# A change to a kernel

A Trainium2 kernel in Tile. Each change is traced through the code before it is run; then its result is given, and at the end why.

## The inputs

From the reference program:

~~~python
D_MODEL = 1024
BATCH = 1
SEQ = 4096
DEPTH = 1
N_META = 16
LRU_WIDTH = 1024
LRU_HEADS = 8
LRU_BLOCK = LRU_WIDTH // LRU_HEADS
CONV_WIDTH = 4
LRU_C = 8.0
RET_HEADS = 8
RET_QK_DIM = 64
RET_V_DIM = 128
RET_QK_WIDTH = RET_HEADS * RET_QK_DIM
RET_WIDTH = RET_HEADS * RET_V_DIM
CHUNK = 128
ROPE_BASE = 10000.0
MIX_WIDTH = LRU_WIDTH + RET_WIDTH
SPLIT_SIZES = (LRU_WIDTH, LRU_WIDTH, RET_QK_WIDTH, RET_QK_WIDTH, RET_WIDTH, RET_WIDTH)
IN_WIDTH = sum(SPLIT_SIZES)
EPS = 1e-6
kernel_name = 'hymba_style_rglru_retention_hybrid'
_first_inputs = setup_inputs
_narrow_inputs = setup_inputs
~~~

The reference program's inputs, by name, type and shape:

~~~text
x: float32 [1, 4096, 1024]
meta_tokens: float32 [16, 1024]
norm_gain: float32 [1, 1024]
w_in: float32 [1, 1024, 5120]
conv_w: float32 [1, 4, 1024]
conv_b: float32 [1, 1024]
w_rg: float32 [1, 8, 128, 128]
b_rg: float32 [1, 1024]
w_ig: float32 [1, 8, 128, 128]
b_ig: float32 [1, 1024]
lru_lambda: float32 [1, 1024]
ret_norm_gain: float32 [1, 1024]
w_out: float32 [1, 2048, 1024]
final_norm_gain: float32 [1024]
~~~

## The kernel

This version passes the check below. Parts that the changes do not touch are left out, as marked.

~~~python
import math
from contextlib import ExitStack
import numpy as np
import concourse.bass as bass
import concourse.tile as tile
from concourse import mybir
from concourse._compat import with_exitstack
F32 = mybir.dt.float32
F32R = mybir.dt.float32r
AF = mybir.ActivationFunctionType
ALU = mybir.AluOpType
PSUM = bass.MemoryType.PSUM
DRAM = bass.MemoryType.DRAM
P = 128
D = 1024
KT = D // P
SEQ = 4096
NM = 16
NT = SEQ // P
HEADS = 8
QK = 64
VD = 128
EPS = 1e-6
LW = 1024
TB = 512
NBIG = 28
@with_exitstack
def hybrid_kernel(ctx: ExitStack, tc: tile.TileContext, xa, x, meta, w_in, w_out,
                  w_rg, w_ig, vecs, fgain, trig, trigm, mask, dec, ident, out):
    nc = tc.nc
    store = nc.sync
    cpool = ctx.enter_context(tc.tile_pool(name="const", bufs=1))
    big = ctx.enter_context(tc.tile_pool(name="big", bufs=NBIG))
    raws = ctx.enter_context(tc.tile_pool(name="raws", bufs=6))
    dpool = ctx.enter_context(tc.tile_pool(name="dpool", bufs=1, space=DRAM))
    psp = ctx.enter_context(tc.tile_pool(name="psp", bufs=2, space=PSUM))
    acd = ctx.enter_context(ExitStack())
    mp = acd.enter_context(tc.tile_pool(name="mp", bufs=2))
    ydram = [dpool.tile([P, 8, P], F32, name=f"ydram{n}") for n in range(NT)]
    yret = [[dpool.tile([P, 4, P], F32, name=f"yret{n}_{ph}") for ph in range(2)] for n in range(NT)]
    def const(shape, name, src=None, dtype=F32):
        t = cpool.tile(shape, dtype, name=name)
        if src is not None:
            nc.sync.dma_start(out=t, in_=src)
        return t
    vec = const([P, 10, 8], "vec", vecs)
    gain = vec[:, 0, :]
    pm_half = const([P, 8], "pm_half")
    nc.vector.memset(pm_half, -0.5)
    rstd = const([P, NT + 1], "rstd")
    ssum = const([P, NT + 1], "ssum")
    state = const([P, 2, VD], "state")
    es = const([P, NT, 2], "es")
    er = const([P, NT], "er")
    carry = const([P, 4], "carry")
    hist = const([P, 4, 3], "hist")
    hb = const([P, 2, 8], "hb")
    wsc = const([P, 16], "wsc")
    c4 = const([P, 8], "c4")
    cm2 = const([P, 8], "cm2")
    def rsqrt_mean(dst, src, np_, cols, scale):
        nc.gpsimd.tensor_scalar(dst, src, scale, EPS, op0=ALU.mult, op1=ALU.add)
        nc.gpsimd.tensor_tensor(dst, dst, pm_half[:np_, :cols], op=ALU.pow)
    def channel_constants():
        nc.vector.tensor_scalar(hb, vec[:, 2:4, :], 0.5, None, op0=ALU.mult)
# ... lines 66 to 68 left out
        tmp = {}
        for nm in ("ee", "nabs", "z", "zp", "w", "w2", "acc", "ml", "sp"):
            tmp[nm] = const([P, 8], "lam_" + nm)
        ee, nabs, z, zp, w, w2, acc, ml, sp = tmp.values()
        nc.vector.memset(ee, math.e)
        nc.scalar.activation(nabs, lam, AF.Abs)
        nc.vector.tensor_scalar(nabs, nabs, -1.0, None, op0=ALU.mult)
        nc.gpsimd.tensor_tensor(z, ee, nabs, op=ALU.pow)
        nc.vector.tensor_scalar(zp, z, 2.0, None, op0=ALU.add)
        nc.vector.reciprocal(zp, zp)
        nc.vector.tensor_tensor(w, z, zp, op=ALU.mult)
        nc.vector.tensor_tensor(w2, w, w, op=ALU.mult)
        nc.vector.memset(acc, 1.0 / 19.0)
        for n in range(17, 0, -2):
            nc.vector.tensor_tensor(acc, acc, w2, op=ALU.mult)
            nc.vector.tensor_scalar(acc, acc, 1.0 / n, None, op0=ALU.add)
        nc.vector.tensor_tensor(acc, acc, w, op=ALU.mult)
        nc.vector.tensor_scalar(ml, lam, -1.0, 0.0, op0=ALU.mult, op1=ALU.max)
        nc.vector.scalar_tensor_tensor(sp, acc, 2.0, ml, op0=ALU.mult, op1=ALU.add)
        nc.vector.tensor_scalar(c4, sp, 2.0, None, op0=ALU.mult)
        nc.vector.tensor_scalar(cm2, sp, -4.0, None, op0=ALU.mult)
    hi_op = [None]
    def split(src, hi, lo, scale=None):
        if scale is None:
            hi_op[0] = nc.scalar.activation(hi, src, AF.Identity)
            return nc.vector.tensor_tensor(lo, src, hi.bitcast(F32), op=ALU.subtract)
        else:
            nc.scalar.activation(hi, src, AF.Identity, scale=scale)
            nc.vector.scalar_tensor_tensor(lo, src, scale, hi.bitcast(F32),
                                           op0=ALU.mult, op1=ALU.subtract)
    def mm3(ps, a, b, start, stop):
        (ah, al), (bh, bl) = a, b
        nc.tensor.matmul(ps, ah, bh, start=start, stop=False)
        nc.tensor.matmul(ps, ah, bl, start=False, stop=False)
        nc.tensor.matmul(ps, al, bh, start=False, stop=stop)
    w_lru = w_in.rearrange("(k p) c -> p k c", p=P)
    idf = None
    def lru_weight(ph, b, kind, fast):
        c0 = kind * LW + (4 * ph + b) * P
        raw = raws.tile([P, KT, P], F32, tag="raw", name="lraw")
        lloads.append(nc.sync.dma_start(out=raw, in_=w_lru[:, :, c0:c0 + P]))
        hi = big.tile([P, KT, P], F32R, tag="b", name="lwh")
        lo = big.tile([P, KT, P], F32R, tag="b", name="lwl")
        if fast:
            for k in range(KT):
                split(raw[:, k], hi[:, k], lo[:, k], scale=gain[:, k:k + 1])
        else:
            nc.gpsimd.tensor_tensor(raw, raw, gain.unsqueeze(2).to_broadcast([P, KT, P]), op=ALU.mult)
            split(raw, hi, lo)
        return hi, lo
    def gate_weight(ph):
        raw = raws.tile([P, 2, 4, P], F32, tag="raw", name="graw")
        nc.sync.dma_start(out=raw[:, 0], in_=w_rg[4 * ph:4 * ph + 4].rearrange("h i j -> i h j"))
        nc.sync.dma_start(out=raw[:, 1], in_=w_ig[4 * ph:4 * ph + 4].rearrange("h i j -> i h j"))
        hi = big.tile([P, 2, 4, P], F32R, tag="b", name="gwh")
        lo = big.tile([P, 2, 4, P], F32R, tag="b", name="gwl")
        split(raw, hi, lo)
        return hi, lo
    rws, rxs = {}, {}
    xloads = []
    lloads = []
    def ret_w(ph, kind, k2):
        if (ph, kind, k2) not in rws:
            raw = raws.tile([P, 2, 512], F32, tag="raw", name="cwraw")
            if kind == 0:
                for s in range(2):
                    c0 = 2048 + 512 * s + 256 * ph
                    nc.sync.dma_start(out=raw[:, :, s * 256:(s + 1) * 256],
                                      in_=w_lru[:, 2 * k2:2 * k2 + 2, c0:c0 + 256])
            else:
                c0 = 2048 + 1024 * kind + 512 * ph
                nc.sync.dma_start(out=raw, in_=w_lru[:, 2 * k2:2 * k2 + 2, c0:c0 + 512])
            hi = big.tile([P, 2, 512], F32R, tag="b", name="cwh")
            lo = big.tile([P, 2, 512], F32R, tag="b", name="cwl")
            for k in range(2):
                split(raw[:, k], hi[:, k], lo[:, k], scale=gain[:, 2 * k2 + k:2 * k2 + k + 1])
            rws[ph, kind, k2] = (hi, lo)
        return rws[ph, kind, k2]
    def ret_x(ph, n):
        if (ph, n) not in rxs:
            if n < 0:
                raw = raws.tile([P, KT, NM], F32, tag="raw", name="mraw")
                nc.sync.dma_start(out=raw, in_=xa[:, :, 0:NM])
                xm = big.tile([P, KT, P], F32R, tag="b", name="xm")
                nc.gpsimd.memset(xm.bitcast(F32), 0.0)
                split(raw, xm[:, :, 0:NM], xm[:, :, 32:32 + NM])
                rxs[ph, n] = xm
            else:
                i = next(j for j, tt in enumerate(ttiles) if n in tt[2])
                o = (n - ttiles[i][2][0]) * P + (NM if i == 0 else 0)
                parts = []
                for s, nm in enumerate(("xhi", "xlo")):
                    t = big.tile([P, KT, P], F32R, tag="b", name=nm)
                    nc.sync.dma_start(out=t.bitcast(F32), in_=xsd[i][s][:, :, o:o + P])
                    parts.append(t)
                rxs[ph, n] = tuple(parts)
        return rxs[ph, n]
    wst = [[[dpool.tile([P, 2, 512], F32, name=f"wst{h}_{i}_{g}") for g in range(2)] for i in range(8)]
           for h in range(2)]
    hdram = [dpool.tile([P, D], F32, name=f"hdram{n}") for n in range(NT)]
    def stage_w(h, k):
        r = []
        for kk in (k, k + 4):
            t = raws.tile([P, 2, 512], F32, tag="raw", name="sraw")
            r0 = (8 * h + kk) * P
            nc.sync.dma_start(out=t, in_=w_out[r0:r0 + P, :].rearrange("p (c d) -> p c d", c=2))
            nc.scalar.activation(t, t, AF.Identity, scale=wsc[:, 8 * h + kk:8 * h + kk + 1])
            r.append(t)
        (b11, b12), (b21, b22) = [(t[:, 0], t[:, 1]) for t in r]
        def put(i, src):
            store.dma_start(out=wst[h][i][k // 2][:, k % 2, :], in_=src)
# ... lines 180 to 183 left out
        put(5, b11)
        nc.vector.tensor_tensor(b12, b22, b12, op=ALU.subtract)
        put(7, b12)
        nc.vector.tensor_tensor(b22, b22, b11, op=ALU.subtract)
        put(6, b22)
        nc.vector.tensor_tensor(b21, b21, b22, op=ALU.subtract)
        put(4, b21)
    wo = {}
    xwp = osp = gb = None
    chain = []
    def load(out_, in_):
        with ExitStack() as st:
            if chain:
                st.enter_context(tc.issue_after(chain.pop().ins))
            chain.append(nc.sync.dma_start(out=out_, in_=in_))
    ORDER = ((1, 0), (6, 1), (7, 2), (5, 3), (2, 0), (4, 2), (3, 3))
    def out_w(h, i, g):
        if (h, i, g) not in wo:
            raw = raws.tile([P, 2, 512], F32, tag="raw", name="oraw")
            load(raw, wst[h][i][g])
            pool = xwp if i in (3, 4) or (i, g) == (2, 1) else big
            hi = pool.tile([P, 2, 512], F32R, tag="b", name="owh")
            lo = pool.tile([P, 2, 512], F32R, tag="b", name="owl")
            split(raw, hi, lo)
            wo[h, i, g] = (hi, lo)
        return wo[h, i, g]
    class Unit:
        def __init__(self, h, n0, n1):
            self.h, self.n, self.y, self.hi, self.raw = h, (n0, n1), {}, {}, None
        def load(self):
            self.raw = []
            for n in self.n:
                t = raws.tile([P, 2, 4, P], F32, tag="raw", name="yraw")
                if self.h == 0:
                    load(t, ydram[n].rearrange("p (g k) t -> p g k t", g=2))
                else:
                    for ph in range(2):
                        load(t[:, ph], yret[n][ph])
                self.raw.append(t)
        def operand(self, i):
            if self.raw is None:
                self.load()
            (a11, a12), (a21, a22) = [(t[:, 0], t[:, 1]) for t in self.raw]
            if i == 6:
                if osp is None:
                    self.s1 = mp.tile([P, 4, P], F32, tag="mm", name="s1", bufs=4)
                else:
                    self.s1 = osp.tile([P, 4, P], F32, name="s1")
                nc.vector.tensor_tensor(self.s1, a21, a22, op=ALU.add)
                nc.vector.tensor_tensor(a21, a11, a21, op=ALU.subtract)
                nc.vector.tensor_tensor(a11, self.s1, a11, op=ALU.subtract)
            elif i == 3:
                nc.vector.tensor_tensor(a12, a12, a11, op=ALU.subtract)
            src = {1: a11, 6: a11, 7: a21, 5: getattr(self, "s1", None), 2: a12, 4: a22, 3: a12}[i]
            t = big.tile([P, 2, 4, P], F32R, tag="b", name="yop")
            self.y[i] = t
            lo = split(src, t[:, 0], t[:, 1])
            self.hi[i] = hi_op[0]
            return lo
    def residual(u):
        u.r = []
        for n in u.n:
            t = raws.tile([P, D], F32, tag="raw", name="xres")
            load(t, hdram[n])
            u.r.append(t)
    def late_unit(u):
        return u.h == 1 and u.n[1] == NT - 1
    def product(u, i, b):
        if i == 1:
            u.g = [psp.tile([P, 512], F32, tag=t, name=f"o{t}") for t in "abcd"]
        if i == 7:
            u.x = [osp.tile([P, D], F32, name=f"h{j}") for j in range(2)]
            if late_unit(u):
                residual(u)
        yt, ps = u.y[i], u.g[b]
        more = i in (2, 3, 4)
        for k in range(4):
            hi, lo = out_w(u.h, i, k // 2)
            ah, al = yt[:, 0, k, :], yt[:, 1, k, :]
            bh, bl = hi[:, k % 2], lo[:, k % 2]
            nc.tensor.matmul(ps, ah, bh, start=k == 0 and not more, stop=False, skip_group_check=more)
            nc.tensor.matmul(ps, ah, bl, start=False, stop=False, skip_group_check=more)
            mm = nc.tensor.matmul(ps, al, bh, start=False, stop=k == 3, skip_group_check=more)
        return mm
    def combine(u, i):
        g = u.g
        if i == 1:
            u.u = osp.tile([P, 512], F32, name="u2")
            nc.scalar.copy(out=u.u, in_=g[0])
            return
        if i == 6:
            return nc.vector.tensor_tensor(u.u, u.u, g[1], op=ALU.add)
        x0, x1 = u.x
        if i == 7:
            return nc.vector.tensor_tensor(x1[:, 512:], u.u, g[2], op=ALU.add)
        add = lambda o, p, q: nc.vector.tensor_tensor(o, p, q, op=ALU.add)
        if i == 5:
            return add(x1[:, 512:], x1[:, 512:], g[3])
        if late_unit(u):
            r0, r1 = u.r
            if i == 2:
                add(r0[:, 512:], r0[:, 512:], u.u)
                add(r1[:, :512], r1[:, :512], u.u)
                add(x1[:, 512:], r1[:, 512:], x1[:, 512:])
                op = add(x0[:, :512], r0[:, :512], g[0])
                square(u, 1, 1, g[0])
                square(u, 0, 0, g[0])
                return op
            if i == 4:
                op = add(x1[:, :512], r1[:, :512], g[2])
                finished(u, 1, g[2])
            else:
                op = add(x0[:, 512:], r0[:, 512:], g[3])
                finished(u, 0, g[3])
            return op
        if i == 2:
            return nc.scalar.copy(out=x0[:, :512], in_=g[0])
        if i == 4:
            op = add(x1[:, :512], u.u, g[2])
            finished(u, 1, g[2])
        else:
            op = add(x0[:, 512:], u.u, g[3])
            finished(u, 0, g[3])
        return op
    ending = []
    def finished(u, j, sq):
        t, n = u.x[j], u.n[j]
        if u.h == 0:
            nc.gpsimd.dma_start(out=hdram[n], in_=t, accum_op=ALU.add)
            return
        if late_unit(u):
            square(u, j, 1 - j, sq)
            root(t, n)
        else:
            nc.gpsimd.dma_start(out=t, in_=hdram[n], accum_op=ALU.add)
            adding.append((u, j, sq))
    adding = []
    def square(u, j, c, sq):
        n = u.n[j]
        nc.scalar.activation(sq, u.x[j][:, 512 * c:512 * c + 512], AF.Square, accum_out=es[:, n, c:c + 1])
    def root(t, n):
        nc.gpsimd.tensor_scalar(er[:, n:n + 1], es[:, n, 0:1], es[:, n, 1:2], D * EPS,
                                op0=ALU.add, op1=ALU.add)
        nc.gpsimd.tensor_tensor(er[:, n:n + 1], er[:, n:n + 1], pm_half[:, 0:1], op=ALU.pow)
        ending.append((t, n))
    def added(mark, keep=0):
        while len(adding) > keep:
            u, j, sq = adding.pop(0)
            with tc.issue_after(mark.ins):
                for c in range(2):
                    square(u, j, c, sq)
            root(u.x[j], u.n[j])
    def end():
        while ending:
            t, n = ending.pop(0)
            parts = 2 if n >= NT - 2 else 1
            for c in range(parts):
                cols = slice(c * D // parts, (c + 1) * D // parts)
                nc.vector.scalar_tensor_tensor(t[:, cols], t[:, cols], er[:, n:n + 1], gb[:, cols],
                                               op0=ALU.mult, op1=ALU.mult)
                (nc.gpsimd if parts == 1 else nc.sync).dma_start(out=out[n * P:(n + 1) * P, cols], in_=t[:, cols])
    steps = []
    for h in range(2):
        for grp in [(0, 2)] + [(2 * v,) for v in range(2, 16)]:
            us = [Unit(h, n, n + 1) for n in grp]
            steps += [(u, i, b) for i, b in ORDER for u in us]
    def sweep():
        ready = 0
        for s, (u, i, b) in enumerate(steps):
            while ready < (8 if s < 4 else min(len(steps), max(10, s + 9))):
                v, j, _ = steps[ready]
                if j not in v.y:
                    sp = v.operand(j)
                ready += 1
            if s == 4:
                for j, _ in ORDER:
                    for g in range(2):
                        out_w(0, j, g)
            mm = product(u, i, b)
            if s == 3:
                yield mm, sp
                for v, j, _ in steps[:3]:
                    combine(v, j)
            if s >= 3:
                op = combine(u, i)
            if i == 7 or (i, u.n[0]) == (1, 4):
                added(u.hi[i], 2 if i == 1 else 0)
            if i in ((6, 5) if u.n[0] == 4 else (4,)):
                with tc.issue_after(op.ins):
                    end()
            if u.h == 0 and u.n[1] == NT - 1:
                for g in range(2):
                    out_w(1, i, g)
        end()
    bounds = [0, NM + 2 * P] + [NM + 4 * P + TB * i for i in range(8)]
    ttiles = []
    for i in range(len(bounds) - 1):
        lo_, hi_ = bounds[i], bounds[i + 1]
        ttiles.append((lo_, hi_ - lo_, list(range(max(0, (lo_ - NM) // P), (hi_ - NM) // P))))
    xsd = [[dpool.tile([P, KT, tt[1]], F32, name=f"xs{i}_{s}") for s in range(2)]
           for i, tt in enumerate(ttiles)]
    rrow = [dpool.tile([1, TB], F32, name=f"rrow{i}") for i in range(len(ttiles))]
    with ExitStack() as ab:
        tp = ab.enter_context(tc.tile_pool(name="ab_t", bufs=1))
        def stats_tile(n):
            xn = raws.tile([P, D], F32, tag="raw", name="xn")
            if n < 0:
                nc.sync.dma_start(out=xn[:NM], in_=meta)
                nc.scalar.activation(xn[:NM], xn[:NM], AF.Square, accum_out=ssum[:NM, NT:NT + 1])
                rsqrt_mean(rstd[:NM, NT:NT + 1], ssum[:NM, NT:NT + 1], NM, 1, 1.0 / D)
                nc.gpsimd.tensor_copy(out=rstd[32:32 + NM, NT:NT + 1], in_=rstd[:NM, NT:NT + 1])
            else:
                nc.sync.dma_start(out=xn, in_=x[n * P:(n + 1) * P, :])
                nc.scalar.activation(xn, xn, AF.Square, accum_out=ssum[:, n:n + 1])
                rsqrt_mean(rstd[:, n:n + 1], ssum[:, n:n + 1], P, 1, 1.0 / D)
        def stats(i):
            t0, T, tiles = ttiles[i]
            if i == 0:
                stats_tile(-1)
            for n in tiles:
                stats_tile(n)
            if i > 0:
                store.dma_start(out=rrow[i][0, :T].rearrange("(n p) -> p n", p=P),
                                in_=rstd[:, tiles[0]:tiles[-1] + 1])
        def load_rb(ph, i):
            t0, T, tiles = ttiles[i]
            rb = mp.tile([P, TB], F32, tag="rb", name="rb", bufs=2)
            if ph == 0 and i == 0:
                pr = psp.tile([P, TB], F32, tag="c", name="pr")
                nc.tensor.matmul(pr[:, 0:NM], rstd[:NM, NT:NT + 1].to_broadcast([NM, P]), idf[:NM, :NM],
                                 start=True, stop=True)
                for j, n in enumerate(tiles):
                    nc.tensor.matmul(pr[:, NM + j * P:NM + (j + 1) * P],
                                     rstd[:, n:n + 1].to_broadcast([P, P]), idf, start=True, stop=True)
                nc.vector.tensor_copy(out=rb[:, :T], in_=pr[:, :T])
                store.dma_start(out=rrow[i][:, :T], in_=rb[0:1, :T])
            else:
                nc.sync.dma_start(out=rb[:, :T],
                                  in_=rrow[i][:, :T].partition_broadcast(P).rearrange("a b c -> a (b c)"))
            return rb
        def load_x(ph, i, k2):
            t0, T, tiles = ttiles[i]
            kk = slice(2 * k2, 2 * k2 + 2)
            if ph == 1 and i > 1:
                parts = []
                for s, nm in enumerate(("xhi", "xlo")):
                    t = big.tile([P, 2, TB], F32R, tag="b", name=nm)
                    nc.sync.dma_start(out=t[:, :, :T].bitcast(F32), in_=xsd[i][s][:, kk, :])
                    parts.append(t)
                return parts
            raw = raws.tile([P, 2, TB], F32, tag="raw", name="xraw")
            xloads.append(nc.sync.dma_start(out=raw[:, :, :T], in_=xa[:, 2 * k2:2 * k2 + 2, t0:t0 + T]))
            hi = big.tile([P, 2, TB], F32R, tag="b", name="xhi")
            lo = big.tile([P, 2, TB], F32R, tag="b", name="xlo")
            if ph == 0 and i == 0 and k2 >= 2:
                nc.scalar.activation(hi[:, :, :T], raw[:, :, :T], AF.Identity)
                nc.gpsimd.tensor_tensor(lo[:, :, :T], raw[:, :, :T], hi[:, :, :T].bitcast(F32), op=ALU.subtract)
            else:
                split(raw[:, :, :T], hi[:, :, :T], lo[:, :, :T])
            return hi, lo
        def keep_x(i, parts):
            with tc.issue_after(lloads[-1].ins):
                for k2, pair in enumerate(parts):
                    for s, t in enumerate(pair):
                        store.dma_start(out=xsd[i][s][:, 2 * k2:2 * k2 + 2, :], in_=t[:, :, :ttiles[i][1]].bitcast(F32))
        def proj(ps, wt, parts, T):
            whi, wlo = wt
            for k in range(KT):
                hi, lo = parts[k // 2]
                mm3(ps[:, :T], (whi[:, k, :], wlo[:, k, :]), (hi[:, k % 2, :T], lo[:, k % 2, :T]),
                    k == 0, k == KT - 1)
        def block_front(ph, i, b, px, rb, T):
            ch = 4 * ph + b
            xl = mp.tile([P, 3 + TB], F32, tag="xlb", name="xlb", bufs=2)
            if i == 0:
                nc.vector.memset(xl[:, 0:3], 0.0)
            else:
                nc.vector.tensor_copy(out=xl[:, 0:3], in_=hist[:, b, :])
            nc.vector.tensor_tensor(xl[:, 3:3 + T], px[:, :T], rb[:, :T], op=ALU.mult)
            nc.vector.tensor_copy(out=hist[:, b, :], in_=xl[:, T:T + 3])
            xc = mp.tile([P, TB], F32, tag="xc", name="xc", bufs=2)
            head = nc.scalar.activation(xc[:, :T], xl[:, 3:3 + T], AF.Identity,
                                 bias=vec[:, 1, ch:ch + 1], scale=vec[:, 9, ch:ch + 1])
            for j in range(3):
                conv = nc.vector.scalar_tensor_tensor(xc[:, :T], xl[:, j:j + T], vec[:, 6 + j, ch:ch + 1],
                                               xc[:, :T], op0=ALU.mult, op1=ALU.add)
            xch = mp.tile([P, TB], F32R, tag="xch", name="xch", bufs=2)
            xcl = mp.tile([P, TB], F32R, tag="xcl", name="xcl", bufs=2)
            split(xc[:, :T], xch[:, :T], xcl[:, :T])
            return xc, xch, xcl, conv, head
        def block_back(ph, gw, st, T):
            b, xc, xch, xcl, pg, rb = st
            ch = 4 * ph + b
            ps = []
            for g in range(2):
                pgt = psp.tile([P, TB], F32, tag="cd"[g], name="pgt")
                mm3(pgt[:, :T], (gw[0][:, g, b, :], gw[1][:, g, b, :]), (xch[:, :T], xcl[:, :T]), True, True)
                ps.append(pgt)
            sg = tp.tile([P, TB], F32, tag="sg", name="sg", bufs=5)
            tg = mp.tile([P, TB], F32, tag="tg", name="tg", bufs=1)
# ... lines 484 to 486 left out
            a = tp.tile([P, TB], F32, tag="a", name="a", bufs=4)
            t = tp.tile([P, TB], F32, tag="t", name="t", bufs=4)
            m = tp.tile([P, TB], F32, tag="m", name="m", bufs=4)
# ... lines 490 to 495 left out
        def tail_roots(backs, T):
            with tc.issue_after(backs[-1][-1].ins):
                for b, a, t, m, sg, ex in backs:
                    nc.scalar.activation(t[:, :T], t[:, :T], AF.Sqrt, scale=0.25)
# ... lines 500 to 512 left out
        lw, gws, xparts = {}, {}, {}
        def get_w(ph, b, kind, fast=False):
            if (ph, b, kind) not in lw:
                lw[ph, b, kind] = lru_weight(ph, b, kind, fast)
            return lw[ph, b, kind]
        def get_x(ph, i, k2):
            if (ph, i, k2) not in xparts:
                xparts[ph, i, k2] = load_x(ph, i, k2)
            return xparts[ph, i, k2]
        def get_g(ph):
            if ph not in gws:
                gws[ph] = gate_weight(ph)
            return gws[ph]
# ... lines 526 to 528 left out
        def finish(prev, conv=None):
            nonlocal backs, tails
            ph, gw, st, Tp, pi_, ptiles = prev
            backs.append(block_back(ph, gw, st, Tp))
            if len(backs) == 4:
                tail_roots(backs, Tp)
                tails = [(ph, pi_, bk, Tp, ptiles) for bk in backs]
                backs = []
            if tails and conv is not None:
                with tc.issue_after(conv.ins):
                    tail(*tails.pop(0))
        for ph in range(2):
            for i, (t0, T, tiles) in enumerate(ttiles):
                if ph == 0 and i == 0:
                    wz = big.tile([P, KT, P], F32R, tag="b", name="wz")
                    nc.vector.memset(wz[:, 0:4, :].bitcast(F32), 0.0)
                    pz = psp.tile([P, TB], F32, tag="c", name="pz")
# ... lines 546 to 557 left out
                for b in range(4):
                    px = psp.tile([P, TB], F32, tag="a", name="px")
                    proj(px, get_w(ph, b, 0), parts, T)
                    pg = psp.tile([P, TB], F32, tag="b", name="pg")
# ... lines 562 to 606 left out
    with ExitStack() as cd:
        tp = cd.enter_context(tc.tile_pool(name="cd_t", bufs=2, reuse_waits="tile"))
        kp = cd.enter_context(tc.tile_pool(name="cd_c", bufs=2, reuse_waits="tile"))
        pads = []
        for nm in ("qbh", "qbl", "sbh", "sbl"):
            t = kp.tile([P, 2, 2, P], F32R, name=nm, bufs=1)
# ... lines 613 to 615 left out
        def transpose4(dst, src):
            sv = src.rearrange("p (a g e) -> p a g e", a=4, g=4)
            for g in range(4):
                for q in range(4):
                    ins = nc.vector.transpose(dst[32 * g:32 * g + 32, :, 32 * q:32 * q + 32],
                                              sv[32 * q:32 * q + 32, :, g, :])
            return ins
        def state_parts():
            for j in range(2):
                r = slice(64 * j, 64 * j + 64)
                nc.scalar.copy(out=sbh[r, :, j, :], in_=state[r])
                nc.vector.tensor_tensor(sbl[r, :, j, :], state[r], sbh[r, :, j, :].bitcast(F32), op=ALU.subtract)
        late = []
        for ph in range(2):
            wts = {}
            def weights(kind):
                return [ret_w(ph, kind, k2) for k2 in range(4)]
            def proj(kind, xs):
                wt = weights(kind)
                ps = psp.tile([P, 512], F32, tag="abb"[kind], name=f"ps{kind}")
                xh, xl = xs
                for k in range(KT):
                    hi, lo = wt[k // 2]
                    mm3(ps, (xh[:, k, :], xl[:, k, :]), (hi[:, k % 2], lo[:, k % 2]), k == 0, k == KT - 1)
                return ps
            def proj_meta(kind, xm, c0):
                wt = weights(kind)
                ps = psp.tile([P, 512], F32, tag="ab"[kind], name=f"psm{kind}")
# ... lines 644 to 648 left out
                t = mp.tile([NM, 512], F32, tag="mm", name="mt", bufs=4)
                nc.scalar.activation(t[:, c0:], ps[32:32 + NM, c0:], AF.Identity, scale=rm32)
                r = mp.tile([NM, 512], F32, tag="mm", name="mr", bufs=4)
                nc.vector.scalar_tensor_tensor(r[:, c0:], ps[:NM, c0:], rm, t[:, c0:], op0=ALU.mult, op1=ALU.add)
                return r
            def rope(src, tg, rows, h0, h1, col, dcols):
                nh = h1 - h0
                pv = src[:rows, h0 * QK:h1 * QK].rearrange("p (h d) -> p h d", d=QK)
                m1 = mp.tile([P, 8, QK], F32, tag="tg", name="m1", bufs=1)
                m2 = mp.tile([P, 8, QK], F32, tag="xc", name="m2")
                rd = mp.tile([P, 8, QK], F32, tag="rb", name="rd")
                if col is None:
                    sc = dcols
                else:
                    sc = mp.tile([P, 8], F32, tag="sc", name="sc")
# ... lines 664 to 674 left out
            def front_qk(n):
                cur = {"n": n, "xs": ret_x(ph, n)}
                tg = mp.tile([P, 128], F32, tag="trig", name="tg")
# ... lines 678 to 686 left out
                kn = tp.tile([P, 2, 256], F32R, tag="kn", name="kn")
# ... lines 688 to 690 left out
            def front_v(cur):
                n = cur["n"]
                pv_ = proj(1, cur["xs"])
                v = mp.tile([P, 512], F32, tag="xc", name="v")
                nc.scalar.activation(v, pv_, AF.Identity, scale=rstd[:, n:n + 1])
                cur["v"] = v
                if n < NT - 1:
                    vh = mp.tile([P, 512], F32R, tag="xch", name="vh")
                    vl = mp.tile([P, 512], F32R, tag="xcl", name="vl")
                    split(v, vh, vl)
                    cur["vs"] = (vh, vl)
            def front_g(cur):
                n = cur["n"]
                pg = proj(2, cur["xs"])
                gs = tp.tile([P, 512], F32, tag="gs", name="gs")
                th = tp.tile([P, 512], F32, tag="th", name="th", bufs=1)
                hr = tp.tile([P, 1], F32, tag="hr", name="hr")
                nc.gpsimd.tensor_scalar(hr, rstd[:, n:n + 1], 0.5, None, op0=ALU.mult)
                nc.scalar.activation(th, pg, AF.Tanh, scale=hr)
                nc.scalar.activation(gs, pg, AF.Identity, scale=rstd[:, n:n + 1])
                nc.vector.scalar_tensor_tensor(gs, th, 1.0, gs, op0=ALU.add, op1=ALU.mult)
                cur["gs"] = gs
                pT = tp.tile([P, 4, P], F32, tag="pT", name="pT", bufs=1)
                cur["tr"] = transpose4(pT, cur["rd"].rearrange("p h d -> p (h d)"))
                qh = tp.tile([P, 4, P], F32R, tag="qh", name="qh")
                ql = tp.tile([P, 4, P], F32R, tag="ql", name="ql")
                split(pT, qh, ql)
                for j in range(2):
                    r = slice(64 * j, 64 * j + 64)
                    nc.scalar.copy(out=qbh[r, :, j, :], in_=pT[r, 0:2, :])
                    nc.scalar.copy(out=qbl[r, :, j, :], in_=ql[r, 0:2, :].bitcast(F32))
                cur["q"] = (qh, ql)
            def back_s(st):
                qh, ql = st["q"]
                pS = psp.tile([P, 4, P], F32, tag="c", name="pS")
                for p2 in range(2):
                    mm3(pS[:, 2 * p2:2 * p2 + 2, :], (qh[:, 2 + p2, :], ql[:, 2 + p2, :]),
                        (qbh[:, p2], qbl[:, p2]), True, True)
                sm = tp.tile([P, 4, P], F32, tag="sm", name="sm")
                nc.vector.tensor_tensor(sm, pS, msk.rearrange("p (h c) -> p h c", c=P), op=ALU.mult)
                st["sm"] = sm
            def back_o(st):
                n, sm, v, kn = st["n"], st["sm"], st["v"], st["kn"]
                qh, ql = st["q"]
                po = psp.tile([P, 4, VD], F32, tag="d", name="po")
                for p2 in range(2):
                    mm3(po[:, 2 * p2:2 * p2 + 2, :], (qh[:, p2, :], ql[:, p2, :]), (sbh[:, p2], sbl[:, p2]),
                        True, False)
                    for j in range(2):
                        h = 2 * p2 + j
                        nc.tensor.matmul(po[:, h, :], sm[:, h, :], v[:, h * VD:(h + 1) * VD],
                                         start=False, stop=(j == 1))
                if n < NT - 1:
                    vh, vl = st["vs"]
                    pkv = psp.tile([P, 2, 2, VD], F32, tag="d", name="pkv")
                    for p2 in range(2):
                        c = slice(p2 * 128, p2 * 128 + 128)
                        c2 = slice(p2 * 256, p2 * 256 + 256)
                        mm3(pkv[:, p2], (kn[:, 0, c], kn[:, 1, c]), (vh[:, c2], vl[:, c2]), True, True)
                    for p2 in range(2):
                        for j in range(2):
                            r = slice(64 * j, 64 * j + 64)
                            nc.vector.scalar_tensor_tensor(state[r, p2, :], state[r, p2, :], dc[r, 2, p2:p2 + 1],
                                                           pkv[r, p2, j, :], op0=ALU.mult, op1=ALU.add)
                    state_parts()
                mv = tp.tile([P, 4, 2], F32, tag="mv", name="mv")
                bs = tp.tile([P, 4, 6], F32, tag="bs", name="bs")
# ... lines 758 to 760 left out
                rs = tp.tile([P, 4], F32, tag="rs", name="rs")
                rsqrt_mean(rs, mv[:, :, 1], P, 4, 1.0)
                nb = tp.tile([P, 4], F32, tag="nb", name="nb")
                nc.gpsimd.tensor_tensor(nb, mv[:, :, 0], rs, op=ALU.mult)
                nc.gpsimd.tensor_scalar(nb, nb, -1.0, None, op0=ALU.mult)
                on = mp.tile([P, 4, VD], F32, tag="xlb", name="on")
                for h in range(4):
                    nc.scalar.activation(on[:, h, :], po[:, h, :], AF.Identity, bias=nb[:, h:h + 1],
                                         scale=rs[:, h:h + 1])
                st["on"] = on
            def back_g(st):
                on = st["on"]
                nc.vector.tensor_tensor(on, on, st["gs"].rearrange("p (h d) -> p h d", d=VD), op=ALU.mult)
            def back_y(st, ph=ph):
                n, on = st["n"], st["on"]
                yt = mp.tile([P, 16, 32], F32, tag="mm", name="yt", bufs=4)
                nc.vector.transpose(yt.rearrange("p b t -> p (b t)"), on.rearrange("p h d -> p (h d)"))
                dst = yret[n][ph].rearrange("(e g) k t -> e (g k) t", g=4)
                for a in range(4):
                    r = slice(32 * a, 32 * a + 32)
                    store.dma_start(out=dst[:, :, r], in_=yt[r])
            msk = kp.tile([P, 4 * P], F32, tag="msk", name="msk", bufs=1)
            dc = mp.tile([P, 3, 8], F32, tag="dc", name="dc")
            tgm = mp.tile([P, 128], F32, tag="trig", name="tgm")
            weights(0)
            xm = ret_x(ph, -1)
            with tc.issue_after(xloads[-1].ins):
                nc.sync.dma_start(out=tgm[:NM], in_=trigm)
                nc.sync.dma_start(out=dc, in_=dec[ph])
                nc.sync.dma_start(out=msk, in_=mask[ph])
            mk = proj_meta(0, xm, 256)
            cur = front_qk(0)
# ... lines 793 to 796 left out
            pkv = psp.tile([P, 2, 2, VD], F32, tag="d", name="pkvm")
            for h in range(4):
                p2, j = divmod(h, 2)
                nc.tensor.matmul(pkv[64 * j:64 * j + 64, p2, j, :], rdm[:NM, 4 + h, :], vm[:, h * VD:(h + 1) * VD],
                                 start=True, stop=True)
            for j in range(2):
                r = slice(64 * j, 64 * j + 64)
                nc.scalar.copy(out=state[r], in_=pkv[r, :, j, :])
            state_parts()
            front_g(cur)
            with tc.issue_after(cur["tr"].ins):
                for st, bg, by in late:
                    bg(st)
                    by(st)
            prev, prev2 = cur, None
            for n in range(1, NT + 1):
                cur = front_qk(n) if n < NT else None
                if n == NT - 1:
                    if ph == 0:
                        for k2 in range(4):
                            ret_w(1, 0, k2)
                    else:
                        for g in range(2):
                            out_w(0, 1, g)
                back_s(prev)
                if cur is not None:
                    front_v(cur)
                if n == NT - 1:
                    if ph == 0:
                        ret_x(1, -1)
                        for k2 in range(4):
                            ret_w(1, 1, k2)
                    else:
                        for g in range(2):
                            out_w(0, 6, g)
                if cur is not None:
                    front_g(cur)
                if n == NT - 1:
                    if ph == 0:
                        ret_x(1, 0)
                    else:
                        for g in range(2):
                            out_w(0, 7, g)
                back_o(prev)
                if ph == 0 and n == NT:
                    late = [(prev2, back_g, back_y), (prev, back_g, back_y)]
                elif prev2 is not None:
                    with tc.issue_after((cur or prev)["tr"].ins):
                        back_g(prev2)
                        back_y(prev2)
                prev, prev2 = cur, prev
            if ph == 1:
                sw = sweep()
                mark, sp = next(sw)
                with tc.issue_after(sp.ins):
                    back_g(prev2)
                    back_y(prev2)
    acd.close()
    with ExitStack() as ee_:
        xwp = ee_.enter_context(tc.tile_pool(name="e_w", bufs=10, reuse_waits="tile"))
        osp = ee_.enter_context(tc.tile_pool(name="e_s", bufs=2, reuse_waits="tile"))
        gb = osp.tile([P, D], F32, name="gb", bufs=1)
        nc.sync.dma_start(out=gb, in_=fgain.partition_broadcast(P).rearrange("a b c -> a (b c)"))
        nc.vector.tensor_scalar(gb, gb, math.sqrt(D), None, op0=ALU.mult)
        for _ in sw:
            pass
def _tables():
    f = np.float32
    half = QK // 2
    inv = (10000.0 ** (-np.arange(half, dtype=np.float64) / half)).astype(f)
    ang = (np.arange(NM + SEQ, dtype=f)[:, None] * inv[None, :]).astype(f).astype(np.float64)
    cos, sin = np.cos(ang), np.sin(ang)
    tab = np.concatenate([cos, cos, -sin, sin], axis=1).astype(f)
    trigm = tab[:NM]
    trig = tab[NM:].reshape(NT, P, 128)
    lg = np.log1p(-np.exp2(-5.0 - np.arange(HEADS, dtype=np.float64)))
    idx = np.arange(P, dtype=np.float64)
# ... lines 874 to 876 left out
        ph, j = divmod(h, 4)
# ... lines 878 to 882 left out
    for ph in range(2):
# ... lines 884 to 887 left out
def kernel(**inputs):
# ... lines 889 to 913 left out
    }
    nc = _bacc.Bacc("TRN2", target_bir_lowering=False, num_devices=1)
    feed, args = {}, []
    for name, a in arrays.items():
        a = np.ascontiguousarray(a)
        feed[f"in_{name}_dram"] = a
        args.append(nc.dram_tensor(f"in_{name}_dram", a.shape, mybir.dt.from_np(a.dtype),
                                   kind="ExternalInput").ap())
    args.append(nc.dram_tensor("out_0_dram", (SEQ, D), F32, kind="ExternalOutput").ap())
    with tile.TileContext(nc, schedule_with_timeline_sim=True) as tc:
        hybrid_kernel(tc, *args)
    r = _run(nc, [feed], core_ids=[0])
    return r.results[0]["out_0_dram"].reshape(1, SEQ, D)
~~~

## The check

Each version is built for the chip and then run in the instruction-level simulator with its race detector on. The run must end, and the outputs must be finite and agree with the reference within bounds. A version can fail by a data race, a semaphore race, a deadlock, NaN or inf, wrong values, a read of memory that it has not written, or a refusal by the build. The simulator fills memory that was never written with NaN and refuses most reads of bytes that still belong to an earlier tile. Tile gives a tile its slot at its first write; tiles of one tag take their slots in the order in which the code first writes them, while other ready work may be reordered; a deadlock over slots is found when the kernel is built.

## Change 1, to the kernel above

~~~diff
--- before.py
+++ after.py
@@ -51,6 +51,7 @@
     ssum = const([P, NT + 1], "ssum")
     state = const([P, 2, VD], "state")
     es = const([P, NT, 2], "es")
+    e2 = const([P, 2], "e2")
     er = const([P, NT], "er")
     carry = const([P, 4], "carry")
     hist = const([P, 4, 3], "hist")
@@ -190,6 +191,7 @@
         put(4, b21)
     wo = {}
     xwp = osp = gb = None
+    junk = []
     chain = []
     def load(out_, in_):
         with ExitStack() as st:
@@ -228,7 +230,7 @@
                 if osp is None:
                     self.s1 = mp.tile([P, 4, P], F32, tag="mm", name="s1", bufs=4)
                 else:
-                    self.s1 = osp.tile([P, 4, P], F32, name="s1")
+                    self.s1 = osp.tile([P, 4, P], F32, name="s1", bufs=1)
                 nc.vector.tensor_tensor(self.s1, a21, a22, op=ALU.add)
                 nc.vector.tensor_tensor(a21, a11, a21, op=ALU.subtract)
                 nc.vector.tensor_tensor(a11, self.s1, a11, op=ALU.subtract)
@@ -257,13 +259,16 @@
                 residual(u)
         yt, ps = u.y[i], u.g[b]
         more = i in (2, 3, 4)
-        for k in range(4):
-            hi, lo = out_w(u.h, i, k // 2)
-            ah, al = yt[:, 0, k, :], yt[:, 1, k, :]
-            bh, bl = hi[:, k % 2], lo[:, k % 2]
-            nc.tensor.matmul(ps, ah, bh, start=k == 0 and not more, stop=False, skip_group_check=more)
-            nc.tensor.matmul(ps, ah, bl, start=False, stop=False, skip_group_check=more)
-            mm = nc.tensor.matmul(ps, al, bh, start=False, stop=k == 3, skip_group_check=more)
+        w = 256 if i == 3 and late_unit(u) else 512
+        for c in range(0, 512, w):
+            for k in range(4):
+                hi, lo = out_w(u.h, i, k // 2)
+                ah, al = yt[:, 0, k, :], yt[:, 1, k, :]
+                bh, bl = hi[:, k % 2, c:c + w], lo[:, k % 2, c:c + w]
+                o = ps[:, c:c + w]
+                nc.tensor.matmul(o, ah, bh, start=k == 0 and not more, stop=False, skip_group_check=more)
+                nc.tensor.matmul(o, ah, bl, start=False, stop=False, skip_group_check=more)
+                mm = nc.tensor.matmul(o, al, bh, start=False, stop=k == 3, skip_group_check=more)
         return mm
     def combine(u, i):
         g = u.g
@@ -286,41 +291,59 @@
                 add(r1[:, :512], r1[:, :512], u.u)
                 add(x1[:, 512:], r1[:, 512:], x1[:, 512:])
                 op = add(x0[:, :512], r0[:, :512], g[0])
-                square(u, 1, 1, g[0])
-                square(u, 0, 0, g[0])
+                square(u, 1, 1)
+                square(u, 0, 0)
                 return op
             if i == 4:
                 op = add(x1[:, :512], r1[:, :512], g[2])
-                finished(u, 1, g[2])
+                finished(u, 1)
             else:
-                op = add(x0[:, 512:], r0[:, 512:], g[3])
-                finished(u, 0, g[3])
+                for c in range(2):
+                    op = add(x0[:, 512 + 256 * c:768 + 256 * c], r0[:, 512 + 256 * c:768 + 256 * c],
+                             g[3][:, 256 * c:256 * c + 256])
+                    square_last(u, c)
+                with tc.issue_after(op.ins):
+                    end()
+                    last_tile(u)
             return op
         if i == 2:
             return nc.scalar.copy(out=x0[:, :512], in_=g[0])
         if i == 4:
             op = add(x1[:, :512], u.u, g[2])
-            finished(u, 1, g[2])
+            finished(u, 1)
         else:
             op = add(x0[:, 512:], u.u, g[3])
-            finished(u, 0, g[3])
+            finished(u, 0)
         return op
     ending = []
-    def finished(u, j, sq):
+    def finished(u, j):
         t, n = u.x[j], u.n[j]
         if u.h == 0:
             nc.gpsimd.dma_start(out=hdram[n], in_=t, accum_op=ALU.add)
             return
         if late_unit(u):
-            square(u, j, 1 - j, sq)
+            square(u, j, 1 - j)
             root(t, n)
         else:
             nc.gpsimd.dma_start(out=t, in_=hdram[n], accum_op=ALU.add)
-            adding.append((u, j, sq))
+            adding.append((u, j))
+    def last_tile(u):
+        t, n, v = u.x[0], u.n[0], u.r[0]
+        nc.gpsimd.tensor_scalar(er[:, n:n + 1], es[:, n, 0:1], e2[:, 0:1], D * EPS, op0=ALU.add, op1=ALU.add)
+        nc.gpsimd.tensor_tensor(er[:, n:n + 1], er[:, n:n + 1], e2[:, 1:2], op=ALU.add)
+        nc.gpsimd.tensor_tensor(er[:, n:n + 1], er[:, n:n + 1], pm_half[:, 0:1], op=ALU.pow)
+        nc.vector.tensor_tensor(v, t, gb, op=ALU.mult)
+        nc.scalar.activation(v[:, :512], v[:, :512], AF.Identity, scale=er[:, n:n + 1])
+        nc.sync.dma_start(out=out[n * P:(n + 1) * P, :512], in_=v[:, :512])
+        nc.vector.tensor_scalar(v[:, 512:], v[:, 512:], er[:, n:n + 1], None, op0=ALU.mult)
+        nc.sync.dma_start(out=out[n * P:(n + 1) * P, 512:], in_=v[:, 512:])
     adding = []
-    def square(u, j, c, sq):
+    def square(u, j, c):
         n = u.n[j]
-        nc.scalar.activation(sq, u.x[j][:, 512 * c:512 * c + 512], AF.Square, accum_out=es[:, n, c:c + 1])
+        nc.scalar.activation(junk[0], u.x[j][:, 512 * c:512 * c + 512], AF.Square, accum_out=es[:, n, c:c + 1])
+    def square_last(u, c):
+        cols = slice(512 + 256 * c, 768 + 256 * c)
+        nc.scalar.activation(junk[0][:, :256], u.x[0][:, cols], AF.Square, accum_out=e2[:, c:c + 1])
     def root(t, n):
         nc.gpsimd.tensor_scalar(er[:, n:n + 1], es[:, n, 0:1], es[:, n, 1:2], D * EPS,
                                 op0=ALU.add, op1=ALU.add)
@@ -328,10 +351,10 @@
         ending.append((t, n))
     def added(mark, keep=0):
         while len(adding) > keep:
-            u, j, sq = adding.pop(0)
+            u, j = adding.pop(0)
             with tc.issue_after(mark.ins):
                 for c in range(2):
-                    square(u, j, c, sq)
+                    square(u, j, c)
             root(u.x[j], u.n[j])
     def end():
         while ending:
@@ -349,6 +372,12 @@
             steps += [(u, i, b) for i, b in ORDER for u in us]
     def sweep():
         ready = 0
+        while ready < 8:
+            v, j, _ = steps[ready]
+            sp = v.operand(j)
+            ready += 1
+            if ready % 4 == 0:
+                yield None
         for s, (u, i, b) in enumerate(steps):
             while ready < (8 if s < 4 else min(len(steps), max(10, s + 9))):
                 v, j, _ = steps[ready]
@@ -368,7 +397,10 @@
                 op = combine(u, i)
             if i == 7 or (i, u.n[0]) == (1, 4):
                 added(u.hi[i], 2 if i == 1 else 0)
-            if i in ((6, 5) if u.n[0] == 4 else (4,)):
+            if i in ((6, 5) if u.n[0] == 4 else (4,)) and not late_unit(u):
+                with tc.issue_after(op.ins):
+                    end()
+            if late_unit(u) and i == 2:
                 with tc.issue_after(op.ins):
                     end()
             if u.h == 0 and u.n[1] == NT - 1:
@@ -819,6 +851,8 @@
                         for g in range(2):
                             out_w(0, 1, g)
                 back_s(prev)
+                if ph == 1 and n == NT:
+                    next(sw)
                 if cur is not None:
                     front_v(cur)
                 if n == NT - 1:
@@ -829,6 +863,8 @@
                     else:
                         for g in range(2):
                             out_w(0, 6, g)
+                        sw = sweep()
+                        next(sw)
                 if cur is not None:
                     front_g(cur)
                 if n == NT - 1:
@@ -846,7 +882,6 @@
                         back_y(prev2)
                 prev, prev2 = cur, prev
             if ph == 1:
-                sw = sweep()
                 mark, sp = next(sw)
                 with tc.issue_after(sp.ins):
                     back_g(prev2)
@@ -855,6 +890,7 @@
     with ExitStack() as ee_:
         xwp = ee_.enter_context(tc.tile_pool(name="e_w", bufs=10, reuse_waits="tile"))
         osp = ee_.enter_context(tc.tile_pool(name="e_s", bufs=2, reuse_waits="tile"))
+        junk.append(osp.tile([P, 512], F32, name="junk", bufs=1))
         gb = osp.tile([P, D], F32, name="gb", bufs=1)
         nc.sync.dma_start(out=gb, in_=fgain.partition_broadcast(P).rearrange("a b c -> a (b c)"))
         nc.vector.tensor_scalar(gb, gb, math.sqrt(D), None, op0=ALU.mult)
~~~

### Trace

1. The diff in order.
 - `e2 = const([P, 2], "e2")`: 8 bytes per partition of constants. `junk = []`: a Python list.
 - `self.s1 = osp.tile(..., bufs=1)`: the `s1` tag in `osp` goes from two slots (pool default) to one.
 - `product`: for the late unit at i=3, two 256-column halves of bank `g[3]`.
 - `combine`, `finished`, `square`: squares go to `junk[0]` instead of PSUM; the late i=3 sum is halved, with `square_last`, `end` and `last_tile` after it.
 - `last_tile`, `square_last`: new work on `er`, `es`, `e2`, `u.r[0]`, `gb` and `out`.
 - `added`: entries lose `sq`.
 - `sweep`: a loop issues the first eight operands, with a bare yield after four and after eight; the `end()` condition changes.
 - Phase 1: the generator is created at n=31, with `next(sw)` at n=31, n=32 and after the loop.
 - `junk.append(osp.tile([P, 512], ...))`: 2 KiB in `osp`.

2. Generator protocol. For h=0, `grp=(0, 2)` makes units A (tiles 0,1) and B (tiles 2,3). The first eight steps are A1, B1, A6, B6, A7, B7, A5, B5.
 - The first `next` (n=31) issues four operands, the second (n=32) the other four.
 - The third enters the `for`. While s<4 the bound is 8, so no operand is repeated. It yields `mm, sp` at s=3, with `sp` bound by B5.
 - The unpack `mark, sp = next(sw)` meets that third yield. The protocol is sound.

3. Are the early unit loads safe in `raw` (six slots)? A and B take four slots, held until their i=3 operands. Two remain for `out_w(0, 7, g)`, each released by its split. At s=4, `out_w` sends the rest through `raw` too. `ydram` for h=0 is produced in the earlier phase (its tail lines are left out), and that program order is unchanged. Closed.

4. Is there room in `big` (28 slots) at n=31? Retention weights take 3·4·2 = 24 and x takes 2, leaving 2.
 - After `front_qk(31)` kind 0 returns 8: 10 free. `out_w(0,1)` takes 4: 6.
 - `front_v(31)` returns 8: 14. `out_w(0,6)` takes 4: 10. Four operands: 6.
 - `front_g(31)` returns 8 weights and 2 x tiles: 16. `out_w(0,7)` takes 4: 12. Four operands: 8.

 No first write waits on a later one here.

5. The `mm` tag in `mp`, four slots. `osp` is None during the first eight operands, so A and B take `s1` there. The order is s1(A), s1(B), yt29, yt30, yt31. Tile yt31 needs any one of the four slots back; the last read of s1(A) is A5 at n=32, before the final `back_y`. Closed.

6. With `osp` live, is one `s1` slot enough? For single units, such as tiles (4,5), operand order is 1, 6, 7, 5, 2, 4, 3. `s1` is written at 6 and last read at 5, and the next unit's 6 comes later. One slot suffices.

7. Does a pair ever meet `osp`? The line `for h in range(2): for grp in [(0, 2)] + ...` builds the pair for h=1 too. h=0 has 14 + 14·7 = 112 steps, so the h=1 pair C, D starts at 112: C1 112, D1 113, C6 114, D6 115, C7 116, D7 117, C5 118, D5 119. By then `osp` is set, so both use `osp.tile(..., name="s1", bufs=1)`.

8. Follow the slot.
 - C6 writes s1(C). The last reader of s1(C) is the split of C5, through the map entry `5: getattr(self, "s1", None)`.
 - D6 begins with `nc.vector.tensor_tensor(self.s1, a21, a22, op=ALU.add)`, the first write of s1(D). It needs the only slot, so it waits until C5 has read s1(C).

9. Can C5 be scheduled ahead of D6? C5 has its data once C6 is done, and ready work may be reordered. But the split of C5 first-writes its `yop`, tag `b`, and D6 also takes a `yop` of tag `b`, earlier in the code. First writes of one tag keep code order, so yop(D6) precedes yop(C5).
 - yop(D6) is written from `a11`, itself made by `nc.vector.tensor_tensor(a11, self.s1, a11, op=ALU.subtract)`, which reads s1(D).
 - The chain is: s1(D) waits for the release of s1(C); that waits for C5's split; that waits for yop(D6) to be first-written; that needs s1(D).

 The cycle closes on every schedule. With two slots, s1(C) and s1(D) coexisted and no edge of this kind arose.

10. Does lookahead alter this? At s=106 `ready` reaches 115 and issues C6 (index 114); D6 comes at s=107 and C5 at s=110. Issue is strictly by index, so D6 always comes first. More free `big` slots would not help, since the edge is order, not space.

11. Remaining places: `junk`. It is appended to the list before the sweep resumes, and every `square` runs after that. It is write-only, all by ScalarE. In `osp`, `s1` loses 2 KiB and `junk` adds 2 KiB; `e2` is tiny. Fine.

12. `last_tile` reads `es[:, n, 0:1]`, written by `square(u, 0, 0)` at i=2, and `e2[:, 0]` and `e2[:, 1]`, by `square_last`; it overwrites `u.r[0]` through `v`, after the adds that read it. The GpSimd operands are all SBUF, as the Trainium skill's "PSUM — Partial Sum Buffer" requires. The sum of three squares plus `D * EPS`, to the power −0.5, times `gb` (already scaled by sqrt(D)) is the right norm.

13. The late i=3 product. Both halves run with `start` false, so no bits are cleared. Bank `g[3]` was opened by i=5 over all 512 columns, so each half accumulates onto it. Tile orders the half adds behind the matmuls. The late tile 31 enters `ending` at i=4 and is flushed by the `end()` in i=3's combine, so no output tile is lost.

14. Weighing. The PSUM, norm and generator changes hold. The one fault is the single `s1` slot under the interleaved h=1 pair, certain by code order and tag order, and met at slot allocation before any value exists. The forecast is a deadlock found when the kernel is built.

Verdict before the run: it deadlocks (chance of passing: 4 in 100).

### Result

The version deadlocked.

~~~text
DeadlockException: Deadlock detected!
Tile s1_23018 (needed by I-23019, InstTensorTensor from kernel.py::234) is waiting for a slot of tag 's1' (without tag= or offset=, a tile's tag is its name) of pool 'e_s' (bufs=1); all of that tag's slots are held by s1_22986.
Tile oraw_23068 (needed by I-23069, InstDMACopy from kernel.py::200) is waiting for a slot of tag 'raw' of pool 'raws' (bufs=6); all of that tag's slots are held by oraw_23040, oraw_23046, yraw_22924, yraw_22927, yraw_22947, yraw_22950.
If the tiles on a line above must be live at the same time, raise bufs= for their tag or give some of them another tag.
  line 959, in kernel: with tile.TileContext(nc, schedule_with_timeline_sim=True) as tc:
~~~

## Trying a fix

Steps 8 and 9 found this: `s1_23018` is s1(D), needed by the add at 234, and `s1_22986` is s1(C), holding the one slot. The four `yraw` tiles belong to C and D; the `oraw` line is likely a consequence. The h=1 pair must become single units.

~~~diff
--- before.py
+++ after.py
@@ -368,5 +368,5 @@
     steps = []
     for h in range(2):
-        for grp in [(0, 2)] + [(2 * v,) for v in range(2, 16)]:
+        for grp in [(0, 2)][h:] + [(2 * v,) for v in range(2 - 2 * h, 16)]:
             us = [Unit(h, n, n + 1) for n in grp]
             steps += [(u, i, b) for i, b in ORDER for u in us]
~~~

For h=1 the units (0,1) and (2,3) now run one after the other, so operand 5 of each precedes the next operand 6 and one `s1` slot serves. h=0 keeps its pair in `mp`. No space is added, and the step count stays 224. The new risk is the release of `h0` and `h1` around tile 4: `end` in the second unit frees the first unit's outputs before tile 4 needs them. A race hidden by the deadlock remains possible. Chance of passing: 85 in 100.

The patched version passed the check.

The run confirms that the build finishes and the check passes; the patched version was not run on a chip. The patch cures the cycle and keeps every line of change 1. It gives up the interleaving of the first two h=1 units. "The h=1 pair must become single units" is too strong: a second `s1` slot would also remove the cycle, if space allows. That the four `yraw` tiles belong to C and D is inferred.

## Why change 1 failed

The rule that decides the case is the one on tags: tiles of one tag are first written in code order, so the `yop` of the second unit's operand 6 stands before the `yop` of the first unit's operand 5, whatever is ready. The cycle closes once `bufs=1` on `s1` meets an interleaved pair. Before the change, the default of two slots in `osp` let both `s1` tiles of the h=1 pair be live together.

On a chip. The build stops while the instructions are being ordered, so no program exists and nothing reaches a chip.

The trace in hindsight. The forecast was right; steps 7 to 9 decided it, and they hold.

Step 3 is off in one detail: of a unit's two `raw` tiles, only the first (`a11`, `a12`) is held until operand 3. The second (`a21`, `a22`) is last read by operand 4, which comes earlier in `ORDER`. This only frees slots sooner, so the step's conclusion stands. The step left the `ydram` writer to omitted lines.

The failing build did not get as far as a simulated run, so it tested none of the squares, the norm and the half products of steps 11 to 13. The patched version keeps those lines and passed, which supports these steps together but proves no hunk alone. Step 6 found one slot enough for single units, and the patch makes every unit whose `s1` comes from `osp` a single one. The h=0 pair still takes its `u2`, `h0` and `h1` tiles there, but its two `s1` tiles come from `mp`.

To carry over. When a tag is cut to one slot, list every place where two units are interleaved, including a group that an outer loop builds again, and check whether the second unit's first write comes before the first unit's last read in the code. Where it does, check whether anything, such as a data dependence, the first-write order of another tag, a full tag or an `issue_after`, keeps that read from going ahead; if nothing does, the write can wait for the slot without closing a cycle.
